# Start of the expert phase brought forward: input tiles all resident, the second-norm buffer moved, prefix sum by doubling, first expert's low parts split on GpSimd

A Trainium2 kernel in raw Bass, reviewed for correctness before it was run.

## The reference

~~~python
import math
import jax, jax.numpy as jnp
from jax import lax
import numpy as np
D_MODEL = 1024
BATCH = 1
SEQ = 1024
DEPTH = 1
MIX_WIDTH = D_MODEL
ATT_WIDTH = MIX_WIDTH // 2
SGU_WIDTH = MIX_WIDTH - ATT_WIDTH
DIFF_HEADS = 4
DIFF_HEAD_DIM = ATT_WIDTH // DIFF_HEADS // 2
DIFF_VALUE_DIM = 2 * DIFF_HEAD_DIM
ROPE_DIM = DIFF_HEAD_DIM // 4
ROPE_THETA = 500000.0
QBLOCK = 128
SGU_GROUPS = 4
SGU_GROUP_WIDTH = SGU_WIDTH // SGU_GROUPS
CHUNK = 128
Q_COLS = DIFF_HEADS * 2 * DIFF_HEAD_DIM
K_COLS = DIFF_HEADS * 2 * DIFF_HEAD_DIM
V_COLS = DIFF_HEADS * DIFF_VALUE_DIM
IN_COLS = Q_COLS + K_COLS + V_COLS + 2 * SGU_WIDTH
N_GROUPS = 4
EXPERTS_PER_GROUP = 8
N_EXPERTS = N_GROUPS * EXPERTS_PER_GROUP
TOP_K_IN_GROUP = 2
D_FF_EXPERT = D_MODEL // 2
RMS_EPS = 1e-6
NEG_INF = -1e30
kernel_name = "hymba_diffattn_sgu_hmoe_layer"
def rms_norm(x, g):
    xf = x.astype(jnp.float32)
    y = xf * lax.rsqrt(jnp.mean(xf * xf, axis=-1, keepdims=True) + RMS_EPS)
    return (y * g.astype(jnp.float32)).astype(x.dtype)
def layer_norm(x, g, b):
    xf = x.astype(jnp.float32)
    mu = jnp.mean(xf, axis=-1, keepdims=True)
    xc = xf - mu
    y = xc * lax.rsqrt(jnp.mean(xc * xc, axis=-1, keepdims=True) + RMS_EPS)
    return (y * g.astype(jnp.float32) + b.astype(jnp.float32)).astype(x.dtype)
def rope_tables(positions):
    inv_freq = ROPE_THETA ** (-jnp.arange(0, ROPE_DIM, 2, dtype=jnp.float32) / ROPE_DIM)
    ang = positions.astype(jnp.float32)[..., None] * inv_freq
    return jnp.cos(ang), jnp.sin(ang)
def apply_partial_rope(x, cos, sin):
    half = ROPE_DIM // 2
    c = cos[:, :, None, None, :]
    s = sin[:, :, None, None, :]
    x1 = x[..., :half].astype(jnp.float32)
    x2 = x[..., half:ROPE_DIM].astype(jnp.float32)
    r1 = (x1 * c - x2 * s).astype(x.dtype)
    r2 = (x1 * s + x2 * c).astype(x.dtype)
    return jnp.concatenate([r1, r2, x[..., ROPE_DIM:]], axis=-1)
def diff_attention(q, k, v, lam):
    B, S, H, _, d = q.shape
    nb = S // QBLOCK
    kt = k.transpose(0, 2, 3, 1, 4)
    vt = v.transpose(0, 2, 1, 3)
    qb = q.transpose(0, 2, 3, 1, 4).reshape(B, H, 2, nb, QBLOCK, d).transpose(3, 0, 1, 2, 4, 5)
    key_pos = jnp.arange(S)
    def block(args):
        q_blk, i = args
        s = jnp.einsum('bhmqd,bhmkd->bhmqk', q_blk, kt, preferred_element_type=jnp.float32)
        q_pos = i * QBLOCK + jnp.arange(QBLOCK)
        mask = key_pos[None, :] <= q_pos[:, None]
        s = jnp.where(mask, s, NEG_INF)
        p = jax.nn.softmax(s, axis=-1)
        a = p[:, :, 0] - lam * p[:, :, 1]
        return jnp.einsum('bhqk,bhkv->bhqv', a.astype(vt.dtype), vt)
    out = lax.map(block, (qb, jnp.arange(nb)))
    return out.transpose(1, 0, 3, 2, 4).reshape(B, S, H, DIFF_VALUE_DIM)
def spatial_gating(u, v, ln_g, ln_b, w_s, b_s):
    B, S, _ = v.shape
    nc = S // CHUNK
    vn = layer_norm(v, ln_g, ln_b)
    vc = vn.reshape(B, nc, CHUNK, SGU_GROUPS, SGU_GROUP_WIDTH)
    w = w_s * jnp.tril(jnp.ones((CHUNK, CHUNK), dtype=w_s.dtype))
    s = jnp.einsum('gts,bcsgd->bctgd', w, vc) + b_s.T[None, None, :, :, None]
    return u * s.reshape(B, S, SGU_WIDTH)
def hier_moe(h, wg, bg, we, be, w_gate, w_up, w_down):
    B, S, D = h.shape
    T = B * S
    xt = h.reshape(T, D)
    g_logits = (xt @ wg).astype(jnp.float32) + bg.astype(jnp.float32)
    g_probs = jax.nn.softmax(g_logits, axis=-1)
    p_grp, grp = lax.top_k(g_probs, 1)
    e_logits = ((xt @ we).astype(jnp.float32) + be.astype(jnp.float32)).reshape(T, N_GROUPS, EXPERTS_PER_GROUP)
    e_logits = jnp.take_along_axis(e_logits, grp[:, :, None], axis=1)[:, 0]
    top_logit, top_e = lax.top_k(e_logits, TOP_K_IN_GROUP)
    gates = p_grp * jax.nn.softmax(top_logit, axis=-1)
    flat_id = (grp * EXPERTS_PER_GROUP + top_e).reshape(-1)
    order = jnp.argsort(flat_id)
    tok = order // TOP_K_IN_GROUP
    xs = xt[tok]
    sizes = jnp.bincount(flat_id, length=N_EXPERTS).astype(jnp.int32)
    hg = lax.ragged_dot(xs, w_gate, sizes)
    hu = lax.ragged_dot(xs, w_up, sizes)
    ys = lax.ragged_dot(jax.nn.silu(hg) * hu, w_down, sizes)
    ys = ys * gates.reshape(-1)[order][:, None].astype(ys.dtype)
    out = jnp.zeros((T, D), dtype=ys.dtype).at[tok].add(ys)
    return out.reshape(B, S, D)
def setup_inputs(seed: int = 0) -> dict:
    key = jax.random.key(seed)
    ks = jax.random.split(key, 24)
    f32 = jnp.float32
    L = DEPTH
    def nrm(k, shape, scale):
        return jax.random.normal(k, shape, f32) * scale
    x = jax.random.normal(ks[0], (BATCH, SEQ, D_MODEL), f32)
    offset = jax.random.randint(ks[1], (BATCH, 1), 0, 4096, dtype=jnp.int32)
    positions = (offset + jnp.arange(SEQ, dtype=jnp.int32)[None, :]).astype(jnp.int32)
    return {
        "x": x,
        "positions": positions,
        "norm_mix_g": 1.0 + nrm(ks[2], (L, D_MODEL), 0.02),
        "w_in": nrm(ks[3], (L, D_MODEL, IN_COLS), D_MODEL ** -0.5),
        "q_norm_g": 1.0 + nrm(ks[4], (L, DIFF_HEAD_DIM), 0.02),
        "k_norm_g": 1.0 + nrm(ks[5], (L, DIFF_HEAD_DIM), 0.02),
        "lambda_q1": nrm(ks[6], (L, DIFF_HEAD_DIM), 0.1),
        "lambda_k1": nrm(ks[7], (L, DIFF_HEAD_DIM), 0.1),
        "lambda_q2": nrm(ks[8], (L, DIFF_HEAD_DIM), 0.1),
        "lambda_k2": nrm(ks[9], (L, DIFF_HEAD_DIM), 0.1),
        "diff_out_norm_g": 1.0 + nrm(ks[10], (L, DIFF_VALUE_DIM), 0.02),
        "sgu_ln_g": 1.0 + nrm(ks[11], (L, SGU_WIDTH), 0.02),
        "sgu_ln_b": nrm(ks[12], (L, SGU_WIDTH), 0.02),
        "sgu_w": nrm(ks[13], (L, SGU_GROUPS, CHUNK, CHUNK), 0.5 * CHUNK ** -0.5),
        "sgu_b": 1.0 + nrm(ks[14], (L, SGU_GROUPS, CHUNK), 0.01),
        "sgu_out_norm_g": 1.0 + nrm(ks[15], (L, SGU_GROUPS, SGU_GROUP_WIDTH), 0.02),
        "w_out": nrm(ks[16], (L, MIX_WIDTH, D_MODEL), MIX_WIDTH ** -0.5),
        "norm_ffn_g": 1.0 + nrm(ks[17], (L, D_MODEL), 0.02),
        "router_group_w": nrm(ks[18], (L, D_MODEL, N_GROUPS), D_MODEL ** -0.5),
        "router_group_b": nrm(ks[19], (L, N_GROUPS), 0.01),
        "router_expert_w": nrm(ks[20], (L, D_MODEL, N_EXPERTS), D_MODEL ** -0.5),
        "router_expert_b": nrm(ks[21], (L, N_EXPERTS), 0.01),
        "expert_w_gate": nrm(ks[22], (L, N_EXPERTS, D_MODEL, D_FF_EXPERT), D_MODEL ** -0.5),
        "expert_w_up": nrm(jax.random.fold_in(ks[22], 1), (L, N_EXPERTS, D_MODEL, D_FF_EXPERT), D_MODEL ** -0.5),
        "expert_w_down": nrm(ks[23], (L, N_EXPERTS, D_FF_EXPERT, D_MODEL), D_FF_EXPERT ** -0.5),
    }
def reference(x, positions, norm_mix_g, w_in, q_norm_g, k_norm_g, lambda_q1, lambda_k1,
              lambda_q2, lambda_k2, diff_out_norm_g, sgu_ln_g, sgu_ln_b, sgu_w, sgu_b,
              sgu_out_norm_g, w_out, norm_ffn_g, router_group_w, router_group_b,
              router_expert_w, router_expert_b, expert_w_gate, expert_w_up, expert_w_down):
    B, S, _ = x.shape
    cos, sin = rope_tables(positions)
    scale = DIFF_HEAD_DIM ** -0.5
    h = x
    for l in range(DEPTH):
        lambda_init = 0.8 - 0.6 * math.exp(-0.3 * l)
        hn = rms_norm(h, norm_mix_g[l])
        proj = hn @ w_in[l]
        q, k, v, su, sv = jnp.split(
            proj, [Q_COLS, Q_COLS + K_COLS, Q_COLS + K_COLS + V_COLS, Q_COLS + K_COLS + V_COLS + SGU_WIDTH], axis=-1)
        q = q.reshape(B, S, DIFF_HEADS, 2, DIFF_HEAD_DIM)
        k = k.reshape(B, S, DIFF_HEADS, 2, DIFF_HEAD_DIM)
        v = v.reshape(B, S, DIFF_HEADS, DIFF_VALUE_DIM)
        q = apply_partial_rope(rms_norm(q, q_norm_g[l]), cos, sin) * scale
        k = apply_partial_rope(rms_norm(k, k_norm_g[l]), cos, sin)
        lam = (jnp.exp(jnp.sum(lambda_q1[l].astype(jnp.float32) * lambda_k1[l].astype(jnp.float32)))
               - jnp.exp(jnp.sum(lambda_q2[l].astype(jnp.float32) * lambda_k2[l].astype(jnp.float32)))
               + lambda_init)
        att = diff_attention(q, k, v, lam)
        att = rms_norm(att, diff_out_norm_g[l]) * (1.0 - lambda_init)
        att = att.reshape(B, S, ATT_WIDTH)
        su = jax.nn.gelu(su, approximate=False)
        sv = jax.nn.gelu(sv, approximate=False)
        sg = spatial_gating(su, sv, sgu_ln_g[l], sgu_ln_b[l], sgu_w[l], sgu_b[l])
        sg = rms_norm(sg.reshape(B, S, SGU_GROUPS, SGU_GROUP_WIDTH), sgu_out_norm_g[l]).reshape(B, S, SGU_WIDTH)
        mix = jnp.concatenate([att, sg], axis=-1)
        h = h + mix @ w_out[l]
        hn = rms_norm(h, norm_ffn_g[l])
        h = h + hier_moe(hn, router_group_w[l], router_group_b[l], router_expert_w[l], router_expert_b[l],
                         expert_w_gate[l], expert_w_up[l], expert_w_down[l])
    return h
_drawn_inputs = setup_inputs
def setup_inputs(seed=0):
    import zlib
    import numpy as np
    out = dict(_drawn_inputs(seed))
    spreads = {}
    factors = {'q_norm_g': 3.97,
     'k_norm_g': 3.273,
     'lambda_q1': 3.238,
     'lambda_k2': 6.891,
     'diff_out_norm_g': 10.377,
     'sgu_ln_g': 113.301,
     'sgu_ln_b': 145.698,
     'sgu_b': 200.0,
     'sgu_out_norm_g': 9.292,
     'router_group_b': 25.046,
     'router_expert_b': 24.66,
     'norm_ffn_g': 5.072}
    for name, (base, spread) in spreads.items():
        noise = np.random.default_rng([zlib.crc32(name.encode()), seed]).standard_normal(out[name].shape)
        drawn = base * np.exp(spread * noise) if base else spread * noise
        out[name] = __import__('jax').numpy.asarray(drawn.astype(out[name].dtype))
    for name, factor in factors.items():
        out[name] = (out[name] * factor).astype(out[name].dtype)
    return out
~~~

## The kernel before

This version passed the check below.

Parts that the change does not touch are left out, as marked.

~~~python
from contextlib import ExitStack
import numpy as np
import concourse.bass as bass
from concourse import mybir
ALU = mybir.AluOpType
ACT = mybir.ActivationFunctionType
AX = mybir.AxisListType
F32 = mybir.dt.float32
F32R = mybir.dt.float32r
BF16 = mybir.dt.bfloat16
I32 = mybir.dt.int32
P = 128
BANK = 512
KB = 1024
D = 1024
SEQ = 1024
T = SEQ // P
KD = D // P
H = 4
DH = 64
QK = 2 * H
ROPE = DH // 4
HALF = ROPE // 2
THETA = 500000.0
G = 4
WB = 512
NB_IN = 5
EPS = 1e-6
LAMBDA_INIT = 0.2
NEG = -1e30
NG, EG = 4, 8
NE = NG * EG
F = 512
OVER = 2 * SEQ // P - 1
NT = NE + OVER + 2
NTHR = SEQ // P - 1
ROUNDS = ((0, 2), (2, 6), (6, OVER))
EMPTY = 1 << 20
SV, SU, Q, K, V = range(5)
COLUMN = {Q: 0, K: 1, V: 2, SU: 3, SV: 4}
STEPS = NB_IN * KD
CHUNKS = 6
AHEAD = 5
CHUNK = 3 * D * F // CHUNKS // P
PROBS = 3
RAW, RING = 8, 4
def build(nc, x, positions, norm_mix_g, w_in, q_norm_g, k_norm_g, lambda_q1, lambda_k1, lambda_q2,
# ... lines 48 to 51 left out
    with ctx:
        hn2_dram = nc.dram_tensor("hn2_rows", [SEQ, D], F32).ap()
        y_dram = nc.dram_tensor("expert_rows", [2 * SEQ, D], F32).ap()
        base = -(-nc.sbuf_base // 64) * 64
        A = base + 31 * KB
        B = A + 64 * KB
        C = B + 80 * KB
# ... lines 59 to 107 left out
        lsum = const("lsum", [P, H * T, 2], F32)
        linv = const("linv", [P, H * T, 2], F32)
        mixc = const("mixc", [P, H * T], F32)
        hn_hi = place("hn_hi", [P, KD, SEQ], F32R, A)
        hn_lo = place("hn_lo", [P, KD, SEQ], F32R, A + 32 * KB)
        qT = place("qT", [P, H, SEQ], F32, A)
        kT = place("kT", [P, H, SEQ], F32, A + 16 * KB)
        att = place("att", [P, T, WB], F32, A + 32 * KB)
        h = place("h", [P, T, D], F32, A)
        hn2 = place("hn2", [P, 2, D], F32, B + 48 * KB)
        sq2 = place("sq2", [P, D], F32, at_gmix)
        hnT2 = place("hnT2", [P, KD, P], F32, at_ln)
        lg = place("lg", [P, T, NG + NE], F32, at_sq)
        actT_hi = place("actT_hi", [P, F // P, P], F32R, A + 36 * KB)
        actT_lo = place("actT_lo", [P, F // P, P], F32R, A + 52 * KB)
        q = place("q", [P, T, WB], F32, B)
        k = place("k", [P, T, WB], F32, B + 16 * KB)
        v = place("v", [P, T, WB], F32, B + 32 * KB)
        sv = place("sv", [P, T, WB], F32, B + 48 * KB)
        su = place("su", [P, T, WB], F32, B + 64 * KB)
        xin = place("xin", [P, 4, D], F32, B)
        xs = place("xs", [P, 2, D], F32, B + 16 * KB)
        sq1 = place("sq1", [P, D], F32, B + 24 * KB)
        wsm = place("wsm", [P, G, P], F32, B + 32 * KB)
        prob = place("prob", [P, PROBS, 2, SEQ], F32, B)
        probT = place("probT", [P, 2, T, P], F32, B + 48 * KB)
        mix_hi = place("mix_hi", [P, 2, KD, P], F32R, B)
        mix_lo = place("mix_lo", [P, 2, KD, P], F32R, B + 8 * KB)
        w_raw = place("w_raw", [P, RAW, WB], F32, C)
        w_hi = place("w_hi", [P, RING, WB], F32R, C + 16 * KB)
# ... lines 138 to 152 left out
        R = A + 38 * KB
        at_r = [R]
        def scratch(name, shape, dt=F32):
            size = int(np.prod(shape[1:])) * (2 if dt == BF16 else 4)
            t = place(name, shape, dt, at_r[0])
# ... lines 158 to 166 left out
        revg = scratch("revg", [P, NG])
        reve = scratch("reve", [P, NE])
        count = scratch("count", [P, P])
        ecol, ocol = count[:, 0:NE], count[:, 0:OVER + 1]
        partition = scratch("partition", [P, 1])
        thr = scratch("thr", [P, NTHR])
        eid = scratch("eid", [P, OVER + 1])
        total = scratch("total", [P, NE])
        nover = scratch("nover", [P, NE])
        cum = scratch("cum", [P, NE])
        offs = scratch("offs", [P, NE])
        place_of = scratch("place_of", [P, 2 * T])
        placei = scratch("placei", [P, 2 * T], I32)
        column = scratch("column", [P, 2 * T])
        row = scratch("row", [P, 2 * T])
        empty = scratch("empty", [P, NT])
        idx1 = scratch("idx1", [P, 1], I32)
        idx2 = scratch("idx2", [P, 1], I32)
        oh1 = scratch("oh1", [P, T, NE])
        oh2 = scratch("oh2", [P, T, NE])
        W0 = C + 16 * KB
        ev = place("ev", [P, T, NE], F32, W0 + 4 * KB)
        rk = place("rk", [P, T, NE], F32, W0 + 5 * KB)
        hot_column = place("hot_column", [P, 2 * T, NT], BF16, W0 + 6 * KB)
        entry = place("entry", [P, NT], F32, W0 + 8 * KB)
        second = place("second", [P, NT], F32, W0 + 9 * KB)
        tri = place("tri", [P, NE, NE], F32, W0 + 10 * KB)
        hot_row = place("hot_row", [P, 2 * T, P], BF16, W0 + 10 * KB)
        cnt = place("cnt", [P, T, NE], BF16, W0 + 14 * KB)
        cmpt = place("cmpt", [P, NE, NE], F32, A + 60 * KB)
        entries = place("entries", [P, 2 * T, 2, NT], BF16, A + 60 * KB)
        slots = place("slots", [P, NT, 2], I32, A + 56 * KB)
        eidi = place("eidi", [P, 2, OVER + 1], I32, A + 57 * KB)
        PS = [ctx.enter_context(nc.psum_tensor(f"ps{i}", [P, 2 * BANK], F32)) for i in range(4)]
        def bank(i):
            return PS[i // 2][:, BANK * (i % 2):BANK * (i % 2) + BANK]
        def sem(name):
            return ctx.enter_context(nc.semaphore(name))
        gmix_in, small_in, wo_in = sem("gmix_in"), sem("small_in"), sem("wo_in")
        hx_in = [sem(f"hx_in{t}") for t in range(T)]
        x_in = [sem(f"x_in{i}") for i in range(4)]
        w_in_sem = [sem(f"w_in{i}") for i in range(RAW)]
        dve_step, pool_step = sem("dve_step"), sem("pool_step")
        ws_out = sem("ws_out")
        made, sin_done, lam_exp, ws_masked, ws_turned, rope_arg, lam_dot = (
            sem(n) for n in ("made", "sin_done", "lam_exp", "ws_masked", "ws_turned", "rope_arg", "lam_dot"))
        ss_ready, xs_ready, x_turned, hn_hi_done, hn_lo_done = (
            sem(n) for n in ("ss_ready", "xs_ready", "x_turned", "hn_hi_done", "hn_lo_done"))
        w_hi_done, w_lo_done, w_used, acc_ready, acc_out = (
            sem(n) for n in ("w_hi_done", "w_lo_done", "w_used", "acc_ready", "acc_out"))
# ... lines 217 to 255 left out
        SMALL = [(lng[:, :], sgu_ln_g.broadcast_to([P, WB])), (lnb[:, :], sgu_ln_b.broadcast_to([P, WB])),
# ... lines 257 to 276 left out
                        e = engine.value_load(eidi[0:1, 0, bass.ds(o - first if first else o, 1)], min_val=0,
                                              max_val=NE)
                        with engine.If(e < NE):
                            tile(o)
        block = ctx.enter_context(nc.Block())
        @block.sync
        def _(sp):
            sp.dma_start(gmix[:, :], norm_mix_g.broadcast_to([P, D])).then_inc(gmix_in, 16)
            for t in range(T):
                if t >= 4:
                    sp.wait_ge(xs_ready, t - 3)
                sp.dma_start(xin[:, t % 4, :], x_t[t]).then_inc(x_in[t % 4], 16)
            for s in range(STEPS):
                if s == RAW:
                    for dst, src in SMALL:
                        sp.dma_start(dst, src, allow_slow_non_contiguous=True).then_inc(small_in, 16)
                if s >= RAW:
                    sp.wait_ge(w_lo_done, s - RAW + 1)
                sp.dma_start(w_raw[:, s % RAW, :], w_slice(s)).then_inc(w_in_sem[s % RAW], 16)
            sp.wait_ge(w_used, STEPS)
            sp.dma_start(wo_raw[:, :, :], w_out[0].rearrange("(k p) n -> p k n", p=P)).then_inc(wo_in, 16)
            sp.wait_ge(s_ready, 2 * H * T)
            for t in range(T):
                sp.dma_start(h[:, t, :], x_t[t]).then_inc(hx_in[t], 16)
            sp.wait_ge(mixed, 2 * T)
            for c in range(CHUNKS):
                sp.dma_start(by_row(ew_raw, c), expert_chunk(0, c)).then_inc(ew_in[c], 16)
            with sp.Fori(0, NE - 1) as i:
                for c in range(CHUNKS):
                    sp.wait_ge(chunk_used, CHUNKS * i + c + 1)
                    sp.dma_start(by_row(ew_raw, c), expert_chunk(i + 1, c)).then_inc(ew_in[c], 16)
            sp.wait_ge(eid_ready, 2)
            def load_more(o):
                weights = sp.value_load(eidi[0:1, 1, bass.ds(o, 1)], min_val=0, max_val=NE - 1)
                for c in range(CHUNKS):
                    sp.wait_ge(chunk_used, CHUNKS * (NE - 1) + CHUNKS * o + c + 1)
                    sp.dma_start(by_row(ew_raw, c), expert_chunk(weights, c)).then_inc(ew_in[c], 16)
            more_tiles(sp, load_more)
            sp.wait_ge(moe_done, 1)
            for t in range(T):
                sp.dma_start(yin[:, t, :, :], y_t[t]).then_inc(yin_sem[t], 16)
            for t in range(T):
                sp.wait_ge(h2_done, t + 1)
                sp.dma_start(out_t[t], h[:, t, :]).then_inc(out_done, 16)
            sp.wait_ge(out_done, 16 * T)
        @block.gpsimd
        def _(pool):
            steps = [0]
            def link(ins):
                steps[0] += 1
                ins.then_inc(pool_step, 1)
                pool.wait_ge(pool_step, steps[0])
            pool.memset(onesb[:, :], 1.0).then_inc(made, 1)
            link(pool.memset(ident[:, :], 0.0))
            pool.affine_select(out=ident[:, :], in_=ident[:, :], compare_op=ALU.not_equal, fill=1.0, base=0,
                               pattern=[[-1, P]], channel_multiplier=1).then_inc(made, 1)
            link(pool.memset(identb[:, :], 0.0))
            pool.affine_select(out=identb[:, :], in_=identb[:, :], compare_op=ALU.not_equal, fill=1.0, base=0,
                               pattern=[[-1, P]], channel_multiplier=1).then_inc(made, 1)
            link(pool.memset(causal[:, :], 0.0))
            pool.affine_select(out=causal[:, :], in_=causal[:, :], compare_op=ALU.is_ge, fill=NEG, base=0,
                               pattern=[[-1, P]], channel_multiplier=1).then_inc(made, 1)
            link(pool.memset(earlier[:, :], 1.0))
            pool.affine_select(out=earlier[:, :], in_=earlier[:, :], compare_op=ALU.is_gt, fill=0.0, base=0,
                               pattern=[[1, P]], channel_multiplier=-1).then_inc(made, 1)
            link(pool.memset(half[:, :], -0.5))
            def rstd(dst, src, n):
                link(pool.tensor_scalar(dst, src, 1.0 / n, EPS, ALU.mult, ALU.add))
                return pool.tensor_tensor(dst, dst, half[:, 0:dst.shape[1]], ALU.pow)
            for t in range(T):
                pool.wait_ge(ss_ready, t + 1)
                rstd(rs[:, t:t + 1], ss[:, t:t + 1], D).then_inc(rs_ready, 1)
            pool.wait_ge(small_in, 16 * len(SMALL))
            pool.affine_select(out=wsm[:, :, :], in_=wsm[:, :, :], compare_op=ALU.is_ge, fill=0.0, base=0,
                               pattern=[[0, G], [-1, P]], channel_multiplier=1).then_inc(ws_masked, 1)
            pool.tensor_scalar(gq[:, :], gq[:, :], DH ** -0.5, None, ALU.mult).then_inc(consts_done, 1)
            pool.tensor_scalar(gatt[:, :], gatt[:, :], 1.0 - LAMBDA_INIT, None, ALU.mult).then_inc(consts_done, 1)
            pool.wait_ge(consts_done, 2)
            for t in range(T):
# ... lines 356 to 360 left out
                link(pool.tensor_tensor(sv[:, t, :], sv[:, t, :], lng[:, :], ALU.mult))
                pool.tensor_tensor(sv[:, t, :], sv[:, t, :], lnb[:, :], ALU.add).then_inc(sv_done, 1)
            rotated = [0]
            def rotate(n):
# ... lines 365 to 372 left out
                for i, (a, b) in enumerate(((x1, c), (x2, s), (x1, s), (x2, c))):
                    steps[0] += 1
                    pool.tensor_tensor(rp[:, i], a, b, ALU.mult).then_inc(pool_step, 1)
                pool.wait_ge(pool_step, steps[0])
                pool.tensor_tensor(x1, rp[:, 0], rp[:, 1], ALU.subtract).then_inc(qk_done, 1)
                pool.tensor_tensor(x2, rp[:, 2], rp[:, 3], ALU.add).then_inc(qk_done, 1)
            pool.wait_ge(sin_done, 2)
            for n in range(2 * T):
# ... lines 381 to 414 left out
            pool.iota(revg[:, :], pattern=[[-1, NG]], base=NG, channel_multiplier=0,
                      allow_small_or_imprecise_dtypes=True).then_inc(rtab, 1)
            pool.iota(reve[:, :], pattern=[[-1, NE]], base=NE, channel_multiplier=0,
                      allow_small_or_imprecise_dtypes=True).then_inc(rtab, 1)
            pool.iota(count[:, :], pattern=[[1, P]], base=0, channel_multiplier=0,
                      allow_small_or_imprecise_dtypes=True).then_inc(rtab, 1)
            pool.iota(partition[:, :], pattern=[[0, 1]], base=0, channel_multiplier=1,
                      allow_small_or_imprecise_dtypes=True).then_inc(rtab, 1)
            pool.iota(thr[:, :], pattern=[[P, NTHR]], base=P, channel_multiplier=0,
                      allow_small_or_imprecise_dtypes=True).then_inc(rtab, 1)
            link(pool.memset(tri[:, :, :], 1.0))
            pool.affine_select(out=tri[:, :, :], in_=tri[:, :, :], compare_op=ALU.is_ge, fill=0.0, base=0,
                               pattern=[[1, NE], [-1, NE]], channel_multiplier=0).then_inc(rtab, 1)
            pool.memset(xg[:, :], 0.0).then_inc(zeroed, 1)
            pool.wait_ge(zeroed, 1)
            pool.wait_ge(slots_ready, 1)
            last_token, last_row = pool.to_reg(SEQ - 1), pool.to_reg(2 * SEQ - 1)
            def fetch_rows(i, is_set, times):
                pool.tensor_copy(idx1[:, :], slots[:, bass.ds(i, 1), 0]).then_inc(is_set, 1)
                for b in range(2):
                    pool.wait_ge(hn2_out[b], 16 * T // 2)
                pool.wait_ge(is_set, times)
                pool.indirect_dma_start(
                    out=xg[:, :], out_offset=None, in_=hn2_dram,
                    in_offset=bass.IndirectOffsetOnAxis(ap=idx1[:, 0:1], axis=0),
# ... lines 440 to 460 left out
                tile(n)
            pool.wait_ge(eid_ready, 2)
            more_tiles(pool, tile, NE + 1)
            pool.memset(idx2[:, :], 0).then_inc(moe_done, 1)
        @block.scalar
        def _(act):
            def copy(dst, src):
                return nc.scalar.activation(dst, src, ACT.Copy)
            def square_x(t):
                act.wait_ge(x_in[t % 4], 16 * (t // 4 + 1))
                if t:
                    act.wait_ge(ss_ready, t)
                nc.scalar.activation(sq1[:, :], xin[:, t % 4, :], ACT.Square,
                                     accum_out=ss[:, t:t + 1]).then_inc(ss_ready, 1)
            def split_w(s):
                act.wait_ge(w_in_sem[s % RAW], 16 * (s // RAW + 1))
                if s >= RING:
                    act.wait_ge(w_used, s - RING + 1)
                copy(w_hi[:, s % RING, :], w_raw[:, s % RAW, :]).then_inc(w_hi_done, 1)
            square_x(0)
            for t in range(T):
                if t + 1 < T:
# ... lines 483 to 491 left out
            act.wait_ge(lam_dot, 1)
            nc.scalar.activation(lam[:, 2:4], lam[:, 0:2], ACT.Exp).then_inc(lam_exp, 1)
            def evacuate(j):
                for t in range(T):
# ... lines 496 to 548 left out
            def norm_out(t):
                act.wait_ge(hn2_ready, t + 1)
                act.dma_start(hn2_dram[P * t:P * t + P, :], hn2[:, t % 2, :]).then_inc(hn2_out[t % 2], 16)
                act.wait_ge(h_turned, t + 1)
                if t:
                    act.wait_ge(logits, t)
                copy(hnT2[:, :, :], PS[1][:, :].rearrange("p (k n) -> p k n", n=P)).then_inc(hT_done, 1)
            upper_mixed(0)
            for t in range(T + 1):
                if t:
                    second_norm(t - 1)
                if t + 1 < T:
                    upper_mixed(t + 1)
                if t:
                    norm_out(t - 1)
            act.wait_ge(gd_ready, 1)
            nc.scalar.activation(gexp[:, :, :], gd[:, :, :], ACT.Exp).then_inc(gexp_done, 1)
            act.wait_ge(dm_ready, 1)
            nc.scalar.activation(r8["e2"][:, :], r8["dm"][:, :], ACT.Exp).then_inc(e2_done, 1)
            def split_chunks(i, chunks):
                for c in chunks:
                    act.wait_ge(ew_in[c], 16 * i + 16)
                    copy(ew_hi[:, c, :], ew_raw[:, c, :]).then_inc(ew_hi_done, 1)
            def turn_rows(i):
                act.wait_ge(rows_turned, i + 1)
                copy(xT_hi[:, :, :], PS[1][:, :].rearrange("p (k n) -> p k n", n=P)).then_inc(xT_hi_done, 1)
            def tile(i, ahead):
                act.wait_ge(chunk_used, CHUNKS * i + 2)
                nc.scalar.activation(gact[:, :], bank(0), ACT.Silu).then_inc(silu_done, 1)
                split_chunks(i, range(AHEAD, CHUNKS))
                act.wait_ge(hid_turned, i + 1)
                copy(actT_hi[:, :, :], bank(4).rearrange("p (k n) -> p k n", n=P)).then_inc(actT_hi_done, 1)
                turn_rows(i + 1)
                if ahead:
                    split_chunks(i + 1, range(AHEAD - 1))
                act.wait_ge(chunk_used, CHUNKS * i + CHUNKS)
                act.wait_ge(idx2_set, i + 1)
                copy(y[:, 0:BANK], bank(6)).then_inc(ya_done, 1)
                if ahead:
                    split_chunks(i + 1, range(AHEAD - 1, AHEAD))
            act.wait_ge(mixed, 2 * T)
            for b in range(2):
                act.wait_ge(hn2_out[b], 16 * T // 2)
            split_chunks(0, range(AHEAD))
            turn_rows(0)
            with act.Fori(0, NE - 1) as i:
                tile(i, True)
            tile(NE - 1, False)
            act.wait_ge(eid_ready, 2)
            def one_more(o):
                split_chunks(o + NE, range(AHEAD))
                tile(o + NE, False)
            more_tiles(act, one_more)
        @block.vector
        def _(dve):
            steps = [0]
            def link(ins):
                steps[0] += 1
                ins.then_inc(dve_step, 1)
                dve.wait_ge(dve_step, steps[0])
            def residual(t, b):
                if b == 0:
                    dve.wait_ge(hx_in[t], 16)
                dve.wait_ge(mixed, 2 * t + b + 1)
                dst = h[:, t, BANK * b:BANK * b + BANK]
                dve.tensor_tensor(dst, bank(4 + b), dst, ALU.add).then_inc(h_ready, 1)
            def take_logits(t):
                dve.wait_ge(logits, t + 1)
                dve.tensor_tensor(lg[:, t, :], bank(6 + t % 2)[:, 0:NG + NE], rbias[:, :], ALU.add).then_inc(lg_done, 1)
            dve.wait_ge(gmix_in, 16)
            def scale_x(t):
                dve.wait_ge(rs_ready, t + 1)
                if t >= 2:
                    dve.wait_ge(x_turned, t - 1)
                dve.scalar_tensor_tensor(out=xs[:, t % 2, :], in0=xin[:, t % 4, :], scalar=rs[:, t:t + 1],
                                         in1=gmix[:, :], op0=ALU.mult, op1=ALU.mult).then_inc(xs_ready, 1)
            def lower(dst, turned, hi, t):
                return dve.tensor_tensor(dst[:, :, P * t:P * t + P],
                                         turned.rearrange("p (k n) -> p k n", n=P),
                                         hi[:, :, P * t:P * t + P].bitcast(F32), ALU.subtract)
            scale_x(0)
            for t in range(T):
                if t + 1 < T:
                    scale_x(t + 1)
                dve.wait_ge(hn_hi_done, t + 1)
                lower(hn_lo, PS[t % 2][:, :], hn_hi, t).then_inc(hn_lo_done, 1)
            def split_w(s):
                dve.wait_ge(w_hi_done, s + 1)
                dve.tensor_tensor(w_lo[:, s % RING, :], w_raw[:, s % RAW, :], w_hi[:, s % RING, :].bitcast(F32),
                                  ALU.subtract).then_inc(w_lo_done, 1)
            for s in range(RING):
                split_w(s)
# ... lines 641 to 646 left out
            ROUND = 1.5 * 2.0 ** 23
# ... lines 648 to 654 left out
            LIM = 3.1415925
# ... lines 656 to 660 left out
            link(dve.tensor_tensor(lam4[:, 0:2, :], lam4[:, 0:2, :], lam4[:, 2:4, :], ALU.mult))
            dve.reduce_sum(lam[:, 0:2], lam4[:, 0:2, :], AX.X).then_inc(lam_dot, 1)
            dve.wait_ge(lam_exp, 1)
            link(dve.tensor_tensor(lam[:, 4:5], lam[:, 3:4], lam[:, 2:3], ALU.subtract))
# ... lines 665 to 673 left out
            def sum_squares(i):
                dve.wait_ge(sq_done, i + 1)
                dve.reduce_sum(sums[:, i % 2, 0:H], sq[:, i % 2, :].rearrange("p (g d) -> p g d", d=P),
                               AX.X).then_inc(sums_done, 1)
            def item(n):
                return (q, k)[n // T][:, n % T, :].rearrange("p (g d) -> p g d", d=DH)
# ... lines 680 to 723 left out
            def combine(u):
# ... lines 725 to 729 left out
                dve.scalar_tensor_tensor(out=prob[:, u % PROBS, 0, 0:P * n], in0=prob[:, u % PROBS, 1, 0:P * n],
                                         scalar=mixc[:, u:u + 1], in1=prob[:, u % PROBS, 0, 0:P * n],
                                         op0=ALU.mult, op1=ALU.add).then_inc(a_ready, 1)
            def head_out(u):
                t, hd = u // H, u % H
# ... lines 735 to 761 left out
            def lower_mixed(t):
                dve.wait_ge(mix_hi_done, t + 1)
                dve.tensor_tensor(mix_lo[:, t % 2, :, :], PS[0][:, :].rearrange("p (k n) -> p k n", n=P),
                                  mix_hi[:, t % 2, :, :].bitcast(F32), ALU.subtract).then_inc(mix_lo_done, 1)
            def second_norm(t):
                dve.wait_ge(rs2_ready, t + 1)
                if t >= 2:
                    dve.wait_ge(hn2_out[t % 2], 16 * (t // 2))
                    dve.wait_ge(h_turned, t - 1)
                dve.scalar_tensor_tensor(out=hn2[:, t % 2, :], in0=h[:, t, :], scalar=rs2[:, t:t + 1],
# ... lines 772 to 777 left out
                    lower_mixed(t + 1)
                if t:
                    second_norm(t - 1)
                if t < T:
                    residual(t, 0)
                if t >= 2:
                    take_logits(t - 2)
            take_logits(T - 1)
            dve.wait_ge(lg_done, T)
            dve.wait_ge(rtab, 6)
            R8 = {n: m[:, :] for n, m in r8.items()}
            def over(m, shape):
                return m.unsqueeze(2).broadcast_to(shape)
            gs, es = [P, T, NG], [P, T, NE]
            link(dve.tensor_reduce(R8["gmax"], lg[:, :, 0:NG], AX.X, ALU.max))
            dve.tensor_tensor(gd[:, :, :], lg[:, :, 0:NG], over(R8["gmax"], gs), ALU.subtract).then_inc(gd_ready, 1)
            dve.wait_ge(gd_ready, 1)
            link(dve.scalar_tensor_tensor(out=grk[:, :, :], in0=gd[:, :, :], scalar=0.0,
                                          in1=revg[:, :].unsqueeze(1).broadcast_to(gs),
# ... lines 797 to 803 left out
            for m, r, oh in (("m1", "r1", oh1), ("m2", "r2", oh2)):
# ... lines 805 to 807 left out
                link(dve.tensor_reduce(R8[r], rk[:, :, :], AX.X, ALU.max))
                link(dve.tensor_tensor(oh[:, :, :], rk[:, :, :], over(R8[r], es), ALU.is_equal))
                if m == "m1":
                    link(dve.scalar_tensor_tensor(out=ev[:, :, :], in0=oh[:, :, :], scalar=4 * NEG, in1=ev[:, :, :],
                                                  op0=ALU.mult, op1=ALU.add))
            dve.tensor_tensor(cnt[:, :, :], oh1[:, :, :], oh2[:, :, :], ALU.add).then_inc(cnt_ready, 1)
            dve.tensor_tensor(R8["dm"], R8["m2"], R8["m1"], ALU.subtract).then_inc(dm_ready, 1)
            dve.wait_ge(counted, 1)
            link(dve.tensor_copy(total[:, :], bank(7)[:, 0:NE]))
            link(dve.tensor_tensor(cmpt[:, :, 0:NTHR], total[:, :].unsqueeze(2).broadcast_to([P, NE, NTHR]),
                                   thr[:, :].unsqueeze(1).broadcast_to([P, NE, NTHR]), ALU.is_gt))
            link(dve.reduce_sum(nover[:, :], cmpt[:, :, 0:NTHR], AX.X))
            link(dve.tensor_tensor(cmpt[:, :, :], tri[:, :, :], nover[:, :].unsqueeze(1).broadcast_to([P, NE, NE]),
                                   ALU.mult))
            link(dve.reduce_sum(cum[:, :], cmpt[:, :, :], AX.X))
            link(dve.tensor_tensor(cmpt[:, 0:OVER + 1, :], cum[:, :].unsqueeze(1).broadcast_to([P, OVER + 1, NE]),
                                   ocol.unsqueeze(2).broadcast_to([P, OVER + 1, NE]), ALU.is_le))
            link(dve.reduce_sum(eid[:, :], cmpt[:, 0:OVER + 1, :], AX.X))
            link(dve.tensor_tensor(offs[:, :], cum[:, :], nover[:, :], ALU.subtract))
            link(dve.tensor_tensor(offs[:, :], offs[:, :], ecol, ALU.subtract))
            link(dve.tensor_scalar(offs[:, :], offs[:, :], float(NE - 1), float(P), ALU.add, ALU.mult))
            pos = bank(6)[:, 0:T * NE].rearrange("p (t e) -> p t e", e=NE)
            link(dve.scalar_tensor_tensor(out=ev[:, :, :], in0=pos, scalar=float(P),
                                          in1=offs[:, :].unsqueeze(1).broadcast_to(es), op0=ALU.is_ge, op1=ALU.mult))
            link(dve.tensor_tensor(ev[:, :, :], pos, ev[:, :, :], ALU.add))
            link(dve.scalar_tensor_tensor(out=ev[:, :, :], in0=ecol.unsqueeze(1).broadcast_to(es), scalar=float(P),
                                          in1=ev[:, :, :], op0=ALU.mult, op1=ALU.add))
            for c, oh in enumerate((oh1, oh2)):
# ... lines 836 to 843 left out
            dve.tensor_tensor(hot_row[:, :, :], row[:, :].unsqueeze(2).broadcast_to(all_rows),
                              count[:, :].unsqueeze(1).broadcast_to(all_rows), ALU.is_equal).then_inc(hot_ready, 1)
            link(dve.tensor_tensor(hot_column[:, :, :], column[:, :].unsqueeze(2).broadcast_to(all_columns),
                                   count[:, 0:NT].unsqueeze(1).broadcast_to(all_columns), ALU.is_equal))
            dve.tensor_tensor(entries[:, :, 0, :], hot_column[:, :, :],
                              count[:, 1:2 * T + 1].unsqueeze(2).broadcast_to(all_columns), ALU.mult)\
                .then_inc(hot_ready, 1)
            dve.tensor_scalar(entries[:, :, 1, :], hot_column[:, :, :], partition[:, 0:1], None, ALU.mult)\
                .then_inc(hot_ready, 1)
            dve.tensor_copy(eidi[:, 0, :], eid[:, :]).then_inc(eid_ready, 1)
            dve.tensor_scalar(eidi[:, 1, :], eid[:, :], float(NE - 1), None, ALU.min).then_inc(eid_ready, 1)
            dve.wait_ge(table_ready, 1)
            link(dve.tensor_scalar(empty[:, :], bank(5)[:, 0:NT], 0.0, float(EMPTY), ALU.is_equal, ALU.mult))
            link(dve.scalar_tensor_tensor(out=entry[:, :], in0=bank(5)[:, 0:NT], scalar=float(P), in1=empty[:, :],
                                          op0=ALU.mult, op1=ALU.add))
            link(dve.scalar_tensor_tensor(out=entry[:, :], in0=entry[:, :], scalar=float(-P),
                                          in1=bank(5)[:, NT:2 * NT], op0=ALU.add, op1=ALU.add))
            link(dve.tensor_scalar(second[:, :], entry[:, :], float(SEQ), float(-SEQ), ALU.is_ge, ALU.mult))
            dve.tensor_copy(slots[:, :, 1], entry[:, :]).then_inc(dve_step, 1)
            steps[0] += 1
            link(dve.tensor_tensor(second[:, :], entry[:, :], second[:, :], ALU.add))
            dve.tensor_copy(slots[:, :, 0], second[:, :]).then_inc(slots_ready, 1)
            dve.wait_ge(gexp_done, 1)
            link(dve.reduce_sum(R8["gsum"], gexp[:, :, :], AX.X))
            dve.wait_ge(e2_done, 1)
            link(dve.tensor_scalar(R8["den"], R8["e2"], 1.0, None, ALU.add))
            link(dve.tensor_tensor(R8["den"], R8["den"], R8["gsum"], ALU.mult))
            link(dve.reciprocal(R8["gate1"], R8["den"]))
            link(dve.tensor_tensor(R8["gate2"], R8["gate1"], R8["e2"], ALU.mult))
            def split_chunks(i, chunks):
                for c in chunks:
                    dve.wait_ge(ew_hi_done, CHUNKS * i + c + 1)
                    dve.tensor_tensor(ew_lo[:, c, :], ew_raw[:, c, :], ew_hi[:, c, :].bitcast(F32), ALU.subtract)\
                        .then_inc(ew_lo_done, 1)
            def turn_rows(i):
                dve.wait_ge(xT_hi_done, i + 1)
                dve.tensor_tensor(xT_lo[:, :, :], PS[1][:, :].rearrange("p (k n) -> p k n", n=P),
                                  xT_hi[:, :, :].bitcast(F32), ALU.subtract).then_inc(xT_lo_done, 1)
            def tile(i, ahead):
                split_chunks(i, range(AHEAD, CHUNKS))
                dve.wait_ge(chunk_used, CHUNKS * i + 4)
                dve.wait_ge(silu_done, i + 1)
                dve.tensor_tensor(hid[:, :], bank(1), gact[:, :], ALU.mult).then_inc(hid_done, 1)
                dve.wait_ge(actT_hi_done, i + 1)
                dve.tensor_tensor(actT_lo[:, :, :], bank(4).rearrange("p (k n) -> p k n", n=P),
                                  actT_hi[:, :, :].bitcast(F32), ALU.subtract).then_inc(actT_lo_done, 1)
                turn_rows(i + 1)
                if ahead:
                    split_chunks(i + 1, range(AHEAD - 1))
                dve.wait_ge(chunk_used, CHUNKS * i + CHUNKS)
                dve.wait_ge(idx2_set, i + 1)
                dve.tensor_copy(y[:, BANK:], bank(7)).then_inc(yb_done, 1)
                if ahead:
                    split_chunks(i + 1, range(AHEAD - 1, AHEAD))
            split_chunks(0, range(AHEAD))
            turn_rows(0)
            with dve.Fori(0, NE - 1) as i:
                tile(i, True)
            tile(NE - 1, False)
            def one_more(o):
                split_chunks(o + NE, range(AHEAD))
                tile(o + NE, False)
            more_tiles(dve, one_more)
            for t in range(T):
                dve.wait_ge(yin_sem[t], 16)
                dve.scalar_tensor_tensor(out=h[:, t, :], in0=yin[:, t, 0, :], scalar=r8["gate1"][:, t:t + 1],
                                         in1=h[:, t, :], op0=ALU.mult, op1=ALU.add).then_inc(h1_done, 1)
                dve.wait_ge(h1_done, t + 1)
                dve.scalar_tensor_tensor(out=h[:, t, :], in0=yin[:, t, 1, :], scalar=r8["gate2"][:, t:t + 1],
                                         in1=h[:, t, :], op0=ALU.mult, op1=ALU.add).then_inc(h2_done, 1)
        @block.tensor
        def _(pe):
# ... lines 916 to 920 left out
            for t in range(T):
                pe.wait_ge(xs_ready, t + 1)
                if t >= 2:
                    pe.wait_ge(hn_lo_done, t - 1)
                turn(PS[t % 2][:, :], xs[:, t % 2, :]).then_inc(x_turned, 1)
            pe.wait_ge(ws_masked, 1)
            for g in range(G):
# ... lines 928 to 981 left out
            def turn_weights(u, group):
                pe.wait_ge(a_ready, u + 1)
                before = done_groups(u - 1) + group
                if before:
                    pe.wait_ge(aT_done, before)
                turn(bank(6), prob[:, u % PROBS, 0, BANK * group:], min(4, u // H + 1 - 4 * group))\
                    .then_inc(a_turned, 1)
# ... lines 989 to 1029 left out
            def turn_normed(t):
                pe.wait_ge(hn2_ready, t + 1)
                if t:
                    pe.wait_ge(hT_done, t)
                turn(PS[1][:, :], hn2[:, t % 2, :]).then_inc(h_turned, 1)
            def router_logits(t):
                pe.wait_ge(hT_done, t + 1)
# ... lines 1037 to 1080 left out
            def tile(i):
                pe.wait_ge(xT_lo_done, i + 1)
                for side in range(2):
                    for kk in range(KD):
                        c, row = 2 * side + kk // (KD // 2), kk % (KD // 2)
                        if row == 0:
                            pe.wait_ge(ew_lo_done, CHUNKS * i + c + 1)
                        ins = product(bank(side), xT_hi[:, kk, :], xT_lo[:, kk, :], by_row(ew_hi, c)[:, row, :],
                                      by_row(ew_lo, c)[:, row, :], kk == 0, kk == KD - 1)
# ... lines 1090 to 1121 left out
_INS = ["x", "positions", "norm_mix_g", "w_in", "q_norm_g", "k_norm_g", "lambda_q1", "lambda_k1", "lambda_q2",
# ... lines 1123 to 1125 left out
def kernel(**inputs):
# ... lines 1127 to 1132 left out
    for name in _INS:
        a = _np.ascontiguousarray(inputs[name])
        arrays[f"in_{name}"] = a
        args.append(nc.dram_tensor(f"in_{name}", a.shape, _mybir.dt.from_np(a.dtype), kind="ExternalInput").ap())
    args.append(nc.dram_tensor("out_0", (1, SEQ, D), F32, kind="ExternalOutput").ap())
# ... lines 1138 to 1141 left out
~~~

## The change

The change shortens the path from the output projection to the first expert tile. All eight input tiles get their own slots so their loads never wait, and `hn2` moves under the last weight chunk so that ScalarE can split the first expert's chunks as soon as mixing ends. GpSimd takes over the low-part subtraction for those chunks while VectorE does the routing. The triangular-matrix prefix sum over experts becomes five shift-and-add steps, and the overflow tile ids are computed after the table operands that TensorE waits for.

~~~diff
--- before.py
+++ after.py
@@ -113,9 +113,9 @@
         qT = place("qT", [P, H, SEQ], F32, A)
         kT = place("kT", [P, H, SEQ], F32, A + 16 * KB)
         att = place("att", [P, T, WB], F32, A + 32 * KB)
         h = place("h", [P, T, D], F32, A)
-        hn2 = place("hn2", [P, 2, D], F32, B + 48 * KB)
+        hn2 = place("hn2", [P, 2, D], F32, B + 40 * KB)
         sq2 = place("sq2", [P, D], F32, at_gmix)
         hnT2 = place("hnT2", [P, KD, P], F32, at_ln)
         lg = place("lg", [P, T, NG + NE], F32, at_sq)
         actT_hi = place("actT_hi", [P, F // P, P], F32R, A + 36 * KB)
@@ -124,9 +124,9 @@
         k = place("k", [P, T, WB], F32, B + 16 * KB)
         v = place("v", [P, T, WB], F32, B + 32 * KB)
         sv = place("sv", [P, T, WB], F32, B + 48 * KB)
         su = place("su", [P, T, WB], F32, B + 64 * KB)
-        xin = place("xin", [P, 4, D], F32, B)
+        xin = place("xin", [P, T, D], F32, B + 40 * KB)
         xs = place("xs", [P, 2, D], F32, B + 16 * KB)
         sq1 = place("sq1", [P, D], F32, B + 24 * KB)
         wsm = place("wsm", [P, G, P], F32, B + 32 * KB)
         prob = place("prob", [P, PROBS, 2, SEQ], F32, B)
@@ -172,9 +172,9 @@
         thr = scratch("thr", [P, NTHR])
         eid = scratch("eid", [P, OVER + 1])
         total = scratch("total", [P, NE])
         nover = scratch("nover", [P, NE])
-        cum = scratch("cum", [P, NE])
+        cum = scratch("cum", [P, 5, NE])
         offs = scratch("offs", [P, NE])
         place_of = scratch("place_of", [P, 2 * T])
         placei = scratch("placei", [P, 2 * T], I32)
         column = scratch("column", [P, 2 * T])
@@ -189,12 +189,11 @@
         rk = place("rk", [P, T, NE], F32, W0 + 5 * KB)
         hot_column = place("hot_column", [P, 2 * T, NT], BF16, W0 + 6 * KB)
         entry = place("entry", [P, NT], F32, W0 + 8 * KB)
         second = place("second", [P, NT], F32, W0 + 9 * KB)
-        tri = place("tri", [P, NE, NE], F32, W0 + 10 * KB)
         hot_row = place("hot_row", [P, 2 * T, P], BF16, W0 + 10 * KB)
         cnt = place("cnt", [P, T, NE], BF16, W0 + 14 * KB)
-        cmpt = place("cmpt", [P, NE, NE], F32, A + 60 * KB)
+        cmpt = place("cmpt", [P, OVER + 1, NE], F32, A + 58 * KB)
         entries = place("entries", [P, 2 * T, 2, NT], BF16, A + 60 * KB)
         slots = place("slots", [P, NT, 2], I32, A + 56 * KB)
         eidi = place("eidi", [P, 2, OVER + 1], I32, A + 57 * KB)
         PS = [ctx.enter_context(nc.psum_tensor(f"ps{i}", [P, 2 * BANK], F32)) for i in range(4)]
@@ -203,9 +202,9 @@
         def sem(name):
             return ctx.enter_context(nc.semaphore(name))
         gmix_in, small_in, wo_in = sem("gmix_in"), sem("small_in"), sem("wo_in")
         hx_in = [sem(f"hx_in{t}") for t in range(T)]
-        x_in = [sem(f"x_in{i}") for i in range(4)]
+        x_in = [sem(f"x_in{t}") for t in range(T)]
         w_in_sem = [sem(f"w_in{i}") for i in range(RAW)]
         dve_step, pool_step = sem("dve_step"), sem("pool_step")
         ws_out = sem("ws_out")
         made, sin_done, lam_exp, ws_masked, ws_turned, rope_arg, lam_dot = (
@@ -282,11 +281,9 @@
         @block.sync
         def _(sp):
             sp.dma_start(gmix[:, :], norm_mix_g.broadcast_to([P, D])).then_inc(gmix_in, 16)
             for t in range(T):
-                if t >= 4:
-                    sp.wait_ge(xs_ready, t - 3)
-                sp.dma_start(xin[:, t % 4, :], x_t[t]).then_inc(x_in[t % 4], 16)
+                sp.dma_start(xin[:, t, :], x_t[t]).then_inc(x_in[t], 16)
             for s in range(STEPS):
                 if s == RAW:
                     for dst, src in SMALL:
                         sp.dma_start(dst, src, allow_slow_non_contiguous=True).then_inc(small_in, 16)
@@ -299,8 +296,11 @@
             for t in range(T):
                 sp.dma_start(h[:, t, :], x_t[t]).then_inc(hx_in[t], 16)
             sp.wait_ge(mixed, 2 * T)
             for c in range(CHUNKS):
+                if c == CHUNKS - 1:
+                    for b in range(2):
+                        sp.wait_ge(hn2_out[b], 16 * T // 2)
                 sp.dma_start(by_row(ew_raw, c), expert_chunk(0, c)).then_inc(ew_in[c], 16)
             with sp.Fori(0, NE - 1) as i:
                 for c in range(CHUNKS):
                     sp.wait_ge(chunk_used, CHUNKS * i + c + 1)
@@ -421,13 +421,14 @@
             pool.iota(partition[:, :], pattern=[[0, 1]], base=0, channel_multiplier=1,
                       allow_small_or_imprecise_dtypes=True).then_inc(rtab, 1)
             pool.iota(thr[:, :], pattern=[[P, NTHR]], base=P, channel_multiplier=0,
                       allow_small_or_imprecise_dtypes=True).then_inc(rtab, 1)
-            link(pool.memset(tri[:, :, :], 1.0))
-            pool.affine_select(out=tri[:, :, :], in_=tri[:, :, :], compare_op=ALU.is_ge, fill=0.0, base=0,
-                               pattern=[[1, NE], [-1, NE]], channel_multiplier=0).then_inc(rtab, 1)
             pool.memset(xg[:, :], 0.0).then_inc(zeroed, 1)
             pool.wait_ge(zeroed, 1)
+            for c in range(AHEAD):
+                pool.wait_ge(ew_hi_done, c + 1)
+                pool.tensor_tensor(ew_lo[:, c, :], ew_raw[:, c, :], ew_hi[:, c, :].bitcast(F32), ALU.subtract)\
+                    .then_inc(ew_lo_done, 1)
             pool.wait_ge(slots_ready, 1)
             last_token, last_row = pool.to_reg(SEQ - 1), pool.to_reg(2 * SEQ - 1)
             def fetch_rows(i, is_set, times):
                 pool.tensor_copy(idx1[:, :], slots[:, bass.ds(i, 1), 0]).then_inc(is_set, 1)
@@ -466,12 +467,12 @@
         def _(act):
             def copy(dst, src):
                 return nc.scalar.activation(dst, src, ACT.Copy)
             def square_x(t):
-                act.wait_ge(x_in[t % 4], 16 * (t // 4 + 1))
+                act.wait_ge(x_in[t], 16)
                 if t:
                     act.wait_ge(ss_ready, t)
-                nc.scalar.activation(sq1[:, :], xin[:, t % 4, :], ACT.Square,
+                nc.scalar.activation(sq1[:, :], xin[:, t, :], ACT.Square,
                                      accum_out=ss[:, t:t + 1]).then_inc(ss_ready, 1)
             def split_w(s):
                 act.wait_ge(w_in_sem[s % RAW], 16 * (s // RAW + 1))
                 if s >= RING:
@@ -560,12 +561,8 @@
                 if t + 1 < T:
                     upper_mixed(t + 1)
                 if t:
                     norm_out(t - 1)
-            act.wait_ge(gd_ready, 1)
-            nc.scalar.activation(gexp[:, :, :], gd[:, :, :], ACT.Exp).then_inc(gexp_done, 1)
-            act.wait_ge(dm_ready, 1)
-            nc.scalar.activation(r8["e2"][:, :], r8["dm"][:, :], ACT.Exp).then_inc(e2_done, 1)
             def split_chunks(i, chunks):
                 for c in chunks:
                     act.wait_ge(ew_in[c], 16 * i + 16)
                     copy(ew_hi[:, c, :], ew_raw[:, c, :]).then_inc(ew_hi_done, 1)
@@ -586,11 +583,13 @@
                 copy(y[:, 0:BANK], bank(6)).then_inc(ya_done, 1)
                 if ahead:
                     split_chunks(i + 1, range(AHEAD - 1, AHEAD))
             act.wait_ge(mixed, 2 * T)
-            for b in range(2):
-                act.wait_ge(hn2_out[b], 16 * T // 2)
             split_chunks(0, range(AHEAD))
+            act.wait_ge(gd_ready, 1)
+            nc.scalar.activation(gexp[:, :, :], gd[:, :, :], ACT.Exp).then_inc(gexp_done, 1)
+            act.wait_ge(dm_ready, 1)
+            nc.scalar.activation(r8["e2"][:, :], r8["dm"][:, :], ACT.Exp).then_inc(e2_done, 1)
             turn_rows(0)
             with act.Fori(0, NE - 1) as i:
                 tile(i, True)
             tile(NE - 1, False)
@@ -619,9 +618,9 @@
             def scale_x(t):
                 dve.wait_ge(rs_ready, t + 1)
                 if t >= 2:
                     dve.wait_ge(x_turned, t - 1)
-                dve.scalar_tensor_tensor(out=xs[:, t % 2, :], in0=xin[:, t % 4, :], scalar=rs[:, t:t + 1],
+                dve.scalar_tensor_tensor(out=xs[:, t % 2, :], in0=xin[:, t, :], scalar=rs[:, t:t + 1],
                                          in1=gmix[:, :], op0=ALU.mult, op1=ALU.mult).then_inc(xs_ready, 1)
             def lower(dst, turned, hi, t):
                 return dve.tensor_tensor(dst[:, :, P * t:P * t + P],
                                          turned.rearrange("p (k n) -> p k n", n=P),
@@ -783,9 +782,9 @@
                 if t >= 2:
                     take_logits(t - 2)
             take_logits(T - 1)
             dve.wait_ge(lg_done, T)
-            dve.wait_ge(rtab, 6)
+            dve.wait_ge(rtab, 5)
             R8 = {n: m[:, :] for n, m in r8.items()}
             def over(m, shape):
                 return m.unsqueeze(2).broadcast_to(shape)
             gs, es = [P, T, NG], [P, T, NE]
@@ -813,18 +812,20 @@
             dve.tensor_tensor(cnt[:, :, :], oh1[:, :, :], oh2[:, :, :], ALU.add).then_inc(cnt_ready, 1)
             dve.tensor_tensor(R8["dm"], R8["m2"], R8["m1"], ALU.subtract).then_inc(dm_ready, 1)
             dve.wait_ge(counted, 1)
             link(dve.tensor_copy(total[:, :], bank(7)[:, 0:NE]))
-            link(dve.tensor_tensor(cmpt[:, :, 0:NTHR], total[:, :].unsqueeze(2).broadcast_to([P, NE, NTHR]),
+            above = cmpt[:, :, :].rearrange("p o e -> p (o e)")[:, 0:NE * NTHR].rearrange("p (e n) -> p e n", n=NTHR)
+            link(dve.tensor_tensor(above, total[:, :].unsqueeze(2).broadcast_to([P, NE, NTHR]),
                                    thr[:, :].unsqueeze(1).broadcast_to([P, NE, NTHR]), ALU.is_gt))
-            link(dve.reduce_sum(nover[:, :], cmpt[:, :, 0:NTHR], AX.X))
-            link(dve.tensor_tensor(cmpt[:, :, :], tri[:, :, :], nover[:, :].unsqueeze(1).broadcast_to([P, NE, NE]),
-                                   ALU.mult))
-            link(dve.reduce_sum(cum[:, :], cmpt[:, :, :], AX.X))
-            link(dve.tensor_tensor(cmpt[:, 0:OVER + 1, :], cum[:, :].unsqueeze(1).broadcast_to([P, OVER + 1, NE]),
-                                   ocol.unsqueeze(2).broadcast_to([P, OVER + 1, NE]), ALU.is_le))
-            link(dve.reduce_sum(eid[:, :], cmpt[:, 0:OVER + 1, :], AX.X))
-            link(dve.tensor_tensor(offs[:, :], cum[:, :], nover[:, :], ALU.subtract))
+            link(dve.reduce_sum(nover[:, :], above, AX.X))
+            before, width = nover, 1
+            for n in range(int(np.log2(NE))):
+                dve.tensor_copy(cum[:, n, 0:width], before[:, 0:width]).then_inc(dve_step, 1)
+                steps[0] += 1
+                link(dve.tensor_tensor(cum[:, n, width:], before[:, width:], before[:, 0:NE - width], ALU.add))
+                before, width = cum[:, n, :], 2 * width
+            all_over = before
+            link(dve.tensor_tensor(offs[:, :], all_over, nover[:, :], ALU.subtract))
             link(dve.tensor_tensor(offs[:, :], offs[:, :], ecol, ALU.subtract))
             link(dve.tensor_scalar(offs[:, :], offs[:, :], float(NE - 1), float(P), ALU.add, ALU.mult))
             pos = bank(6)[:, 0:T * NE].rearrange("p (t e) -> p t e", e=NE)
             link(dve.scalar_tensor_tensor(out=ev[:, :, :], in0=pos, scalar=float(P),
@@ -849,8 +850,11 @@
                               count[:, 1:2 * T + 1].unsqueeze(2).broadcast_to(all_columns), ALU.mult)\
                 .then_inc(hot_ready, 1)
             dve.tensor_scalar(entries[:, :, 1, :], hot_column[:, :, :], partition[:, 0:1], None, ALU.mult)\
                 .then_inc(hot_ready, 1)
+            link(dve.tensor_tensor(cmpt[:, :, :], all_over.unsqueeze(1).broadcast_to([P, OVER + 1, NE]),
+                                   ocol.unsqueeze(2).broadcast_to([P, OVER + 1, NE]), ALU.is_le))
+            link(dve.reduce_sum(eid[:, :], cmpt[:, :, :], AX.X))
             dve.tensor_copy(eidi[:, 0, :], eid[:, :]).then_inc(eid_ready, 1)
             dve.tensor_scalar(eidi[:, 1, :], eid[:, :], float(NE - 1), None, ALU.min).then_inc(eid_ready, 1)
             dve.wait_ge(table_ready, 1)
             link(dve.tensor_scalar(empty[:, :], bank(5)[:, 0:NT], 0.0, float(EMPTY), ALU.is_equal, ALU.mult))
@@ -894,9 +898,8 @@
                 dve.wait_ge(idx2_set, i + 1)
                 dve.tensor_copy(y[:, BANK:], bank(7)).then_inc(yb_done, 1)
                 if ahead:
                     split_chunks(i + 1, range(AHEAD - 1, AHEAD))
-            split_chunks(0, range(AHEAD))
             turn_rows(0)
             with dve.Fori(0, NE - 1) as i:
                 tile(i, True)
             tile(NE - 1, False)
~~~

## The check

The check is the build for the chip, then a run in the instruction-level simulator with its race detector on. The run must end, and the outputs must be finite and agree with the reference within bounds. The ways it can end:

A. it passes
B. a data race: two accesses to the same memory (SBUF, PSUM or DRAM) that nothing orders, a PSUM bank conflict among them
C. a semaphore race: a wait that different increments can meet, or an increment or clear that is not ordered with a wait and can change what the wait sees
D. deadlock or hang: instructions wait on each other for ever, whether the build finds the cycle, the simulator stops, or the run times out
E. NaN or inf turns up in an output or on the way
F. wrong values: finite, but they differ from the reference by more than the check allows
G. a read of memory that was never written or still holds another tile's data, or an access out of bounds
H. the build refuses the kernel: no space, an operand or instruction that the hardware rules do not allow, or a check of the builder such as low-precision accumulation
I. the chip stops the program with an error

## The review, before the run

**1. `hn2` under `ew_raw` chunk 5 (least trusted).** A chunk is 3·1024·512/6/128 = 2048 fp32, which is 8 KB. The placement of `ew_raw` is not shown. The new wait at `c == CHUNKS - 1` together with `hn2` at `B + 40 * KB` fits `ew_raw` at B, so chunk 5 is B+40..48 KB, exactly `hn2`. Slot `hn2[:, 1, :]` is B+44..48.

`hn2[:, t % 2, :]` has two readers. One is ScalarE's store `act.dma_start(hn2_dram[...], hn2[:, t % 2, :]).then_inc(hn2_out[t % 2], 16)`. The other is TensorE's `turn(PS[1][:, :], hn2[:, t % 2, :]).then_inc(h_turned, 1)`. Before chunk 5, sync waits only for `mixed >= 2 * T` and for `hn2_out[b] >= 64`.

- `hn2_out` covers the stores. It covers the transposes only as far as ScalarE had observed them when it issued the last store.
- In `norm_out(7)` the store is issued after `hn2_ready >= 8`; `act.wait_ge(h_turned, t + 1)` comes after it. From `norm_out(6)`, ScalarE has seen `h_turned >= 7`, so tile 6 in slot 0 is safe.
- TensorE's turn of tile 7 waits for `hn2_ready >= 8` and `hT_done >= 7`. It runs beside the store, and nothing that sync waits for follows it.
- `mixed = 16` is earlier still, because tile 7's norm needs the last residual.

The chunk 5 load therefore writes `hn2[:, 1, :]` with no order against TensorE's read of tile 7. The old code wrote over `hn2` from ScalarE's split, after ScalarE itself had waited for `h_turned >= 8` and for `hn2_out`. Moving the overwrite to sync carried only one of those two orders across. The store's latency probably hides this in time, but a happens-before detector reports it. A `sp.wait_ge(h_turned, T)` would close it.

A second doubt lies at the same address. The placement of the split `w_out` is not shown, and B+16..48 is a plausible home for it. An overlap there would also be a race with `second_norm`.

**2. `ew_lo_done` now has two incrementing engines.** GpSimd gives 5 and VectorE gives the sixth in `tile(0)`, so totals still match `CHUNKS * i + c + 1`. VectorE's increment follows `turn_rows(0)`, which needs the gather. GpSimd issues the gather after `idx1`, behind its five subtractions in its own queue. The increments are ordered if the detector accepts in-order increments on one engine, which the old run of VectorE increments already relied on.

**3. ScalarE splitting earlier.** `ew_hi` is written after `act.wait_ge(mixed, 2 * T)`, before the routing exponentials. The visible routing buffers lie in the constants, in A, or from W0+4 KB up, and `ew_hi` inferred at B+48 KB ends at C+16 KB. No cycle appears: ScalarE needs only `ew_in[0..4]`, and GpSimd needs only `ew_hi_done`.

**4. `xin` at B+40..72 KB.** It now lies under `v`, `sv` and `su`. SV is evacuated first, but its accumulation needs every `hn_lo`, and those follow every `scale_x`. Each `x_in[t]` receives 16 once and is waited for at 16. Safe.

**5. Prefix sum.** Widths 1, 2, 4, 8 and 16 fill five separate rows of `cum`, giving an inclusive sum over 32 experts. Each copy increments `dve_step` and is counted, so the following `link` waits for both. Correct.

**6. `cmpt`.** It is 16·32·4 = 2 KB at A+58..60 KB, clear of `eidi` (A+57) and `entries` (A+60). `above` uses 224 of its 512 elements, and both uses are linked. `cum` grows the scratch area by 512 bytes, which probably stays below A+52 KB.

**7. `rtab`.** Five iotas against a wait of 5. Safe.

**8. Numerics and dtypes.** The remainder raw − hi is small and exact. A GpSimd subtract with float32r output is new in the visible code and carries a small build risk.

Chances: A 19%, B 69%, C 4%, D 2%, E 1%, F 2%, G 1%, H 2%, I 0%.

Forecast: B.

## The result

The version failed with a data race.

~~~text
RaceCondition: Single-core race (core 0)
WRITE(ew_raw_127) without proper synchronization with prior op READ(hn2_95) which is PE instruction #2109, but this WRITE is only synchronized with PE instructions through #2100. The current op is SDMA packets on HWDGE queue of SP (qSPDynamicHW) engines 0,1,2,3,4,5,6,7,8,9,10,11,12,13,14,15 (#81 on engine 0).
Prior Instruction I-6423 :  PE Matmult wait:S[hT_done]>=7 out=[dt.float32@ps1_set:[[1024, 128], [1, 128]]] in=[dt.float32@ident_49_set:[[128, 128], [1, 128]], dt.float32@hn2_95_set+1024:[[2048, 128], [1, 128]]] start_tensor_calc=True stop_tensor_calc=True is_transpose=True tile_size=(128, 128) tile_position=(0, 0) 
Current Instruction I-305 :  SP DMACopy wait:S[hn2_out1]>=64 out=[dt.float32@ew_raw_127_set+10240:[[12288, 128], [1024, 2], [1, 1024]]] in=[dt.float32@in_expert_w_down_set+262144:[[1024, 128], [131072, 2], [1, 1024]]] queue=qSPDynamicHW mode=Copy oob_is_err=True cce_op=AluOpType.bypass single_packet=False ant_dge_precooked=True  update:S[ew_in5]+=16
~~~

## The repair

A later version passed the same check. Against the failing version:

~~~diff
--- before.py
+++ after.py
@@ -292,18 +292,19 @@
                 sp.dma_start(w_raw[:, s % RAW, :], w_slice(s)).then_inc(w_in_sem[s % RAW], 16)
             sp.wait_ge(w_used, STEPS)
             sp.dma_start(wo_raw[:, :, :], w_out[0].rearrange("(k p) n -> p k n", p=P)).then_inc(wo_in, 16)
             sp.wait_ge(s_ready, 2 * H * T)
             for t in range(T):
                 sp.dma_start(h[:, t, :], x_t[t]).then_inc(hx_in[t], 16)
             sp.wait_ge(mixed, 2 * T)
             for c in range(CHUNKS):
                 if c == CHUNKS - 1:
+                    sp.wait_ge(h_turned, T)
                     for b in range(2):
                         sp.wait_ge(hn2_out[b], 16 * T // 2)
                 sp.dma_start(by_row(ew_raw, c), expert_chunk(0, c)).then_inc(ew_in[c], 16)
             with sp.Fori(0, NE - 1) as i:
                 for c in range(CHUNKS):
                     sp.wait_ge(chunk_used, CHUNKS * i + c + 1)
                     sp.dma_start(by_row(ew_raw, c), expert_chunk(i + 1, c)).then_inc(ew_in[c], 16)
             sp.wait_ge(eid_ready, 2)
             def load_more(o):
~~~

## Why

**The two accesses.** The change moves `hn2` with `hn2 = place("hn2", [P, 2, D], F32, B + 40 * KB)`. Slot 1 is then B+44 KB to B+48 KB. The writer is `sp.dma_start(by_row(ew_raw, c), expert_chunk(0, c))` at c = 5. Its update is `S[ew_in5]+=16`, and its destination starts at element 10240 and covers two rows of 1024, which is bytes 40 KB to 48 KB of `ew_raw` in each partition. The line that places `ew_raw` is left out, but a start at B makes this range exactly `hn2`, and the tool reports the overlap.

The reader is `turn(PS[1][:, :], hn2[:, t % 2, :])` in `turn_normed`. The reported matmul is a transpose, starts at `hn2_95_set+1024` (slot 1) and carries `wait:S[hT_done]>=7`. In `turn_normed` that wait is `pe.wait_ge(hT_done, t)`, so t = 7, the last tile, and 7 % 2 = 1.

**What orders them.** Before chunk 5, sync waits for `mixed` at 16 and for both `hn2_out` semaphores at 64.

- Each `hn2_out` semaphore receives four stores of 16, so 64 means that all the stores to DRAM have landed.
- It vouches for the transposes only as far as ScalarE had seen them when it issued the store. In `norm_out(7)` the order is `act.wait_ge(hn2_ready, t + 1)`, then the store, then `act.wait_ge(h_turned, t + 1)`. ScalarE's last earlier wait on `h_turned` is the 7 of `norm_out(6)`. The store of tile 7 therefore says nothing of the transpose of tile 7.
- `mixed` at 16 comes before the norm of tile 7.

Both the store and the transpose of tile 7 wait for `hn2_ready` at 8 and then read slot 1. Sync waits only for the store. The tool says so: the write is synchronized with PE "only … through #2100", and the read is #2109.

Before the change, ScalarE waited for `hn2_out` after it had already waited for `h_turned` at 8, and only then began to split. `hn2` at B+48 KB would start just after `ew_raw`, if that lies at B. If the split output `ew_hi` lay there (its placement is left out too), the overwrite came from ScalarE and carried both orders. The change moved it to a queue that carried one.

**The repair.** The shown diff is the single line `sp.wait_ge(h_turned, T)`. The increment sits on the instruction that `turn` returns, once per tile; the body of `turn` is left out, but if that is its last transpose, 8 means that every transpose has finished. Placed before chunk 5, it orders the load after the read, which cures the fault and does not merely quiet the check. The two `hn2_out` waits stay, for the stores. The new wait closes no cycle: the transpose of tile 7 needs `hn2_ready` at 8 and `hT_done` at 7, neither of which needs chunk 5.

Nothing else differs, and that version passed. The resident `xin` tiles, the doubling prefix sum, the moved `cmpt` and `eid`, the reordered ScalarE work and the GpSimd subtractions therefore have no part in the failure.

**Not settled.** The evidence does not show what PE instructions #2100 to #2108 are, which wait supplies the order up to #2100, or whether the transpose read wrong bytes in this run. The message reports missing order, not a bad value.

## On a chip

Harm is possible but depends on timing: the Trainium skill's page "Trainium Architecture — The Big Picture" says that engines synchronize only through semaphores, and none held chunk 5 back until TensorE had read tile 7. If the load landed first, `hnT2` for tile 7 would hold expert weights and its router logits would be wrong. By the code, the store's completion and the five chunk loads queued before it make an early landing unlikely; no chip run is shown.

## The review in hindsight

The review was right in both the letter and the cause. The deciding step was to list the two readers of `hn2`, the store and the transpose, and then ask what each awaited semaphore proves: "It covers the transposes only as far as ScalarE had observed them when it issued the last store." From the order of lines in `norm_out` it found that the store of tile 7 is issued before the wait on `h_turned` at 8. It predicted slot 1 and tile 7, as the tool then reported, and named `sp.wait_ge(h_turned, T)`, which is the repair.

Its second doubt, that the split `w_out` might overlap the new `hn2` address, rested on a placement in lines left out. The repaired version keeps that address and passes, so that doubt was not a fault the check sees. The build risk it noted for the GpSimd subtract with float32r output did not come true either: the failing run got past the build, and the later version passes with it.

## What to carry to other kernels

When a buffer is moved under another one, or its overwrite passes to a different engine's queue, list every reader of the old contents on every engine and find a wait in the new writer for each. A semaphore from one reader, such as a DMA store, does not by itself vouch for a read on another engine: check whether that read was ordered before the store's issue; a wait placed after the issue does not count. Check the last trip separately, since in earlier trips the next trip's waits may supply the order that the last one lacks.
